# A change to a kernel

A Trainium2 kernel in raw Bass. Each change is traced through the code before it is run; then its result is given, and at the end why.

## The inputs

From the reference program:

~~~python
D_MODEL = 1024
BATCH = 1
SEQ = 256
DEPTH = 1
GRID_W = 64
CTX_LEN = 256
HGRN_HEADS = 8
HGRN_EXPAND = 128
HGRN_DIM = HGRN_HEADS * HGRN_EXPAND
HGRN_HEAD_V = HGRN_DIM // HGRN_HEADS
CONV_DIM = D_MODEL
CONV_WIDTH = 31
FFN_DIM = 2816
N_MOD = 9
IN_COLS = 5 * HGRN_DIM + 2 * CONV_DIM
EPS = 1e-6
kernel_name = "hybrid_hgrn2_conformer_dit_block"
_drawn_inputs = setup_inputs
def setup_inputs(seed: int = 0) -> dict:
    key = jax.random.key(seed)
    ks = jax.random.split(key, 32)
    nrm = lambda k, shape, s: jax.random.normal(k, shape, jnp.float32) * s
    D, L = D_MODEL, DEPTH
    lb_base = jnp.linspace(-1.0, 1.0, L + 1, dtype=jnp.float32)[:, None, None]
    return {
        "x": nrm(ks[0], (BATCH, SEQ, D), 1.0),
        "c": nrm(ks[1], (BATCH, D), 1.0),
        "ctx": nrm(ks[2], (BATCH, CTX_LEN, D), 1.0),
        "c_ctx": nrm(ks[3], (D,), 1.0),
        "w_ada": nrm(ks[4], (L, D, N_MOD * D), D ** -0.5),
        "b_ada": nrm(ks[5], (L, N_MOD * D), 0.02),
        "norm_ffn1": 1.0 + nrm(ks[6], (L, D), 0.05),
        "w_ffn1_up": nrm(ks[7], (L, D, 2 * FFN_DIM), D ** -0.5),
        "w_ffn1_down": nrm(ks[8], (L, FFN_DIM, D), FFN_DIM ** -0.5),
        "norm_mix": 1.0 + nrm(ks[9], (L, D), 0.05),
        "w_in": nrm(ks[10], (L, D, IN_COLS), D ** -0.5),
        "lb_logits": lb_base + nrm(ks[11], (L + 1, 2, HGRN_DIM), 0.1),
        "hgrn_norm": 1.0 + nrm(ks[12], (L, HGRN_HEAD_V), 0.05),
        "w_dw": nrm(ks[13], (L, CONV_WIDTH, CONV_DIM), CONV_WIDTH ** -0.5),
        "b_dw": nrm(ks[14], (L, CONV_DIM), 0.02),
        "conv_ln_g": 1.0 + nrm(ks[15], (L, CONV_DIM), 0.05),
        "conv_ln_b": nrm(ks[16], (L, CONV_DIM), 0.02),
        "w_proj_a": nrm(ks[17], (L, HGRN_DIM, D), HGRN_DIM ** -0.5),
        "w_proj_b": nrm(ks[18], (L, CONV_DIM, D), CONV_DIM ** -0.5),
        "w_gate": nrm(ks[19], (L, D, 2 * D), D ** -0.5),
        "b_gate": nrm(ks[20], (L, 2 * D), 0.02),
        "w_o": nrm(ks[21], (L, D, D), D ** -0.5),
        "norm_ffn2": 1.0 + nrm(ks[22], (L, D), 0.05),
        "w_ffn2_up": nrm(ks[23], (L, D, 2 * FFN_DIM), D ** -0.5),
        "w_ffn2_down": nrm(ks[24], (L, FFN_DIM, D), FFN_DIM ** -0.5),
        "final_norm": 1.0 + nrm(ks[25], (D,), 0.05),
    }
def setup_inputs(seed=0):
    import zlib
    import numpy as np
    out = dict(_drawn_inputs(seed))
    spreads = {}
    factors = {'ctx': 8.0,
     'c_ctx': 8.0,
     'norm_mix': 2.928,
     'hgrn_norm': 4.674,
     'b_dw': 8.0,
     'conv_ln_g': 16.849,
     'conv_ln_b': 42.33,
     'b_gate': 8.0,
     'norm_ffn2': 3.007}
    for name, (base, spread) in spreads.items():
        noise = np.random.default_rng([zlib.crc32(name.encode()), seed]).standard_normal(out[name].shape)
        drawn = base * np.exp(spread * noise) if base else spread * noise
        out[name] = __import__('jax').numpy.asarray(drawn.astype(out[name].dtype))
    for name, factor in factors.items():
        out[name] = (out[name] * factor).astype(out[name].dtype)
    return out
~~~

## The kernel

This version passes the check below. Parts that the changes do not touch are left out, as marked.

~~~python
from contextlib import ExitStack
import numpy as np
import concourse.bass as bass
from concourse import mybir
F32 = mybir.dt.float32
F32R = mybir.dt.float32r
U8 = mybir.dt.uint8
ACT = mybir.ActivationFunctionType
ALU = mybir.AluOpType
AX = mybir.AxisListType
P = 128
D = 1024
KC = D // P
T = 256
F = 2816
FC = F // P
# ... lines 17 to 20 left out
ADA = 72
EPS = 1e-6
HG = 4
SUMS = (0, 1, 3, 4)
V_N1, V_NM, V_N2, V_NF = 0, 8, 16, 24
# ... lines 26 to 53 stand in the diff
SPLIT_POOL = (VV, QQ)
def layer(nc, d):
    with ExitStack() as ctx:
        def sem(name):
            return ctx.enter_context(nc.semaphore(name))
        base = (nc.sbuf_base + 31) // 32 * 32
        slab = ctx.enter_context(nc.sbuf_tensor("slab", [P, (nc.sbuf_usable_end - base) // 4 - 16], F32))
        def at(name, shape, offset, dt=F32):
            return nc.alloc_sbuf_tensor_at(name, [P, *shape], dt, offset=base + offset)
        KB = 1024
        h = at("h", [2, KC, T], 0)
        uh = at("uh", [2, KC, T], 16 * KB, F32R)
        ul = at("ul", [2, KC, T], 32 * KB, F32R)
        raw = at("raw", [4, 8, P], 48 * KB)
# ... lines 68 to 73 stand in the diff
        act2_h = at("act2_h", [FC, T], M, F32R)
        act2_l = at("act2_l", [FC, T], M + 22 * KB, F32R)
        q = at("q", [HEADS, T], M)
        khat = at("khat", [2, HG, T], M)
        kdec = at("kdec", [2, HEADS, T], M + 8 * KB)
# ... lines 79 to 99 left out
        hb = at("hb", [KC, T], 0)
        yb = at("yb", [KC, T], 0)
        ga = at("ga", [KC, T], M + 56 * KB)
        ta = at("ta", [2, 512], M + 96 * KB)
# ... lines 104 to 109 stand in the diff
        vecs = at("vecs", [V_END], S0)
        wdw = at("wdw", [TAPS, KC], S0 + 736)
        masks = at("masks", [7, P], S0 + 736, U8)
        mod = at("mod", [ADA, 2], S0 + 1760)
# ... lines 114 to 126 stand in the diff
        ident_in, masks_in, masks_made = sem("ident_in"), sem("masks_in"), sem("masks_made")
        out_sent = sem("out_sent")
# ... lines 129 to 143 stand in the diff
        uf_made, uh_made, ul_made = sem("uf_made"), sem("uh_made"), sem("ul_made")
        out_made = sem("out_made")
        conv_step = sem("conv_step")
        z_step = sem("z_step")
# ... lines 148 to 165 left out
        def lo_wait(eng, n, i=0, per=0):
            a, b = SPLIT_POOL
            if n < a:
                eng.wait_ge(lo_dve, n + 1 + per * i)
            elif n < b:
                eng.wait_ge(lo_pool, n + 1 - a + per * i)
            else:
                eng.wait_ge(lo_dve, n + 1 - (b - a) + per * i)
# ... lines 174 to 211 left out
        def _(sp):
            def load(n, src, k=8, i=0, per=0, shape=None):
                if n >= 4:
                    lo_wait(sp, n - 4, i, per)
                dst = raw[:, n % 4, 0:k]
# ... lines 217 to 237 stand in the diff
                load(GLU + 2 * c + 1, w_in[48 + c])
            for j in range(8):
                load(VV + j, d["w_v"][j // 4, j % 4], 8, shape=2)
            sp.dma_start(ident[:], d["ident"]).then_inc(ident_in, 16)
            sp.dma_start(masks_f[:], d["masks"]).then_inc(masks_in, 16)
# ... lines 243 to 253 left out
            for c in range(KC):
                load(PA + c, d["proj_a"][c])
            for c in range(KC):
                load(WO + c, d["w_o"][c])
# ... lines 258 to 264 stand in the diff
                sp.dma_start(d["out"][c], h[:, 1, c]).then_inc(out_sent, 16)
            sp.wait_ge(out_sent, 16 * KC)
        @block.scalar
        def _(act):
            def hi(n, k=8, i=0, per=0):
                act.wait_ge(raw_in[n % 4], 16 * (n // 4 + 1) + 4 * per * i)
                if n >= 4:
                    act.wait_ge(unit_done, n - 3 + per * i)
                nc.scalar.activation(wh[:, n % 4, 0:k], raw[:, n % 4, 0:k], ACT.Copy).then_inc(hi_made, 1)
            def func(g, dst, src, f, i=0, per=0, unit=0, uper=0, sig=act_made, **kw):
                act.wait_ge(unit_done, unit + 1 + uper * i)
                if g >= 2:
                    act.wait_ge(bank_read, g - 1 + per * i)
                nc.scalar.activation(dst, src, f, **kw).then_inc(sig, 1)
            def square(which, halves, c):
# ... lines 280 to 283 left out
                src = h[:, halves, c]
                dst = ta[:, c % 2, 2 * T - w:2 * T].rearrange("p (a t) -> p a t", t=T)
                nc.scalar.activation(dst, src, ACT.Square).then_inc(sq_made, 1)
            def root(which, a, b, bk=7):
                act.wait_ge(stat_made, which + 1)
                nc.scalar.activation(rstd[:, a:b], ps[:, bk, a:b], ACT.Sqrt, scale=1.0 / D,
                                     bias=eps[:]).then_inc(rms_made, 1)
            def u_hi(which, halves, c):
                act.wait_ge(uf_made, 8 * which + c + 1)
                w = T * (halves.stop - halves.start)
# ... lines 294 to 325 stand in the diff
                ks = ahead(units, after)
# ... lines 327 to 336 stand in the diff
            root(2, 0, T, 5)
            for c in range(KC):
                hi(GLU + 2 * c + 2)
                hi(GLU + 2 * c + 3)
# ... lines 341 to 343 left out
            for c in range(2):
                for j in range(4):
                    hi(VV + 4 * c + j + 2)
                act.wait_ge(unit_done, VV + 4 * c + 4)
# ... lines 348 to 354 left out
            def state_copy(j):
                act.wait_ge(state_ps, j + 1)
                nc.scalar.activation(state[:, j], ps[:, 5, 0:2 * P].rearrange("p (a e) -> p a e", a=2), ACT.Copy,
                                     scale=-1.0).then_inc(state_made, 1)
            for j in range(8):
# ... lines 360 to 365 left out
                nc.scalar.activation(tb[:, j % 2], ps[:, 4], ACT.Copy).then_inc(turned_read, 1)
# ... lines 367 to 371 left out
                if j == 6:
                    act.wait_ge(ln_ps, 2)
                    nc.scalar.activation(rstd[:, T:2 * T], ps[:, 7, 0:T], ACT.Sqrt, scale=1.0 / D,
                                         bias=eps[:]).then_inc(ln_act, 1)
# ... lines 376 to 397 left out
            def z_act(c):
# ... lines 399 to 401 left out
                nc.scalar.activation(tb[:, c % 2, 0:T], hb[:, c], ACT.Sigmoid, scale=vecs[:, V_LNG + c:V_LNG + c + 1],
                                     bias=vecs[:, V_LNB + c:V_LNB + c + 1]).then_inc(zs_made, 1)
# ... lines 404 to 411 left out
            for j in range(8):
                hi(GA + j + 2)
                g = G_GA + j
                func(g, ta[:, j % 2, 0:T], ps[:, bank(g), 0:T], ACT.Sigmoid, unit=GA + j,
                     bias=vecs[:, V_BGATE + j:V_BGATE + j + 1])
# ... lines 417 to 424 left out
            def o_root(b):
# ... lines 426 to 428 left out
                nc.scalar.activation(orms[:].rearrange("p (a h) t -> p a (h t)", a=2),
                                     ps[:, 6 - 2 * b:8 - 2 * b], ACT.Sqrt, scale=1.0 / P,
                                     bias=eps[:]).then_inc(orms_made, 1)
            def o_hi(b):
                act.wait_ge(of_made, b + 1)
                nc.scalar.activation(ozh[:, HG * b:HG * b + HG], onorm[:], ACT.Copy).then_inc(ozh_made, 1)
            tasks = {2: [(o_square, 0)], 3: [(o_root, 0)], 4: [(o_hi, 0), (o_square, 1)], 5: [(o_root, 1)],
                     6: [(o_hi, 1)]}
            for c in range(KC):
# ... lines 438 to 440 left out
                func(g, ta[:, c % 2, 0:T], ps[:, bank(g), 0:T], ACT.Sigmoid, unit=PB + 2 * c + 1,
                     bias=vecs[:, V_BGATE + 8 + c:V_BGATE + 9 + c])
# ... lines 443 to 446 left out
            for c in range(KC):
                hi(PA + c + 2)
                act.wait_ge(yf_made, c + 1)
                nc.scalar.activation(yh[:, c], tb[:, c % 2, 0:T], ACT.Copy).then_inc(yh_made, 1)
            nc.scalar.preload_act_table(ACT.Sqrt)
            for c in range(KC):
                hi(WO + c + 2)
                act.wait_ge(bank_read, G_WO + c + 1)
                square(3, lat, c)
            root(3, T, 2 * T)
            for c in range(KC):
# ... lines 458 to 466 stand in the diff
            nc.gpsimd.memset(ones[:], 1.0).then_inc(ready, 1)
            nc.gpsimd.memset(eps[:], EPS).then_inc(ready, 1)
            pool.wait_ge(unit_done, GLU)
            nc.gpsimd.memset(glu[:, :, 0:PAD], 0.0)
            nc.gpsimd.memset(glu[:, :, PAD + T:GLUW], 0.0).then_inc(ready, 1)
            nc.gpsimd.memset(dec[:, 0, :, T - 1:T], 1.0)
            nc.gpsimd.memset(dec[:, 1, :, 0:1], 1.0).then_inc(ready, 1)
            for n in range(*SPLIT_POOL):
                pool.wait_ge(hi_made, n + 1)
                nc.gpsimd.tensor_tensor(wl[:, n % 4], raw[:, n % 4], wh[:, n % 4].bitcast(F32),
                                        ALU.subtract).then_inc(lo_pool, 1)
# ... lines 478 to 481 left out
            for level in range(1, 8):
                m = 1 << (level - 1)
                for gr in range(2):
# ... lines 485 to 493 left out
                    nc.gpsimd.tensor_tensor(x, x, tk, ALU.mult).then_inc(k_up[gr], 1)
                    even, odd, dst = tot_halves(gr, m)
                    nc.gpsimd.tensor_tensor(dst, even, odd, ALU.mult).then_inc(tot_up[gr], 1)
        @block.vector
        def _(dve):
            links = [0]
            def link(ins):
                links[0] += 1
                ins.then_inc(chain, 1)
                dve.wait_ge(chain, links[0])
            def lo(n, k=8, i=0, per=0):
                dve.wait_ge(hi_made, n + 1 + per * i)
                nc.vector.tensor_tensor(wl[:, n % 4, 0:k], raw[:, n % 4, 0:k], wh[:, n % 4, 0:k].bitcast(F32),
# ... lines 507 to 532 stand in the diff
                dve.wait_ge(sq_made, n + 1)
                if c:
                    dve.wait_ge(ssq_made, n)
                    nc.vector.tensor_tensor(ssq[:, a:b], ssq[:, a:b], ta[:, c % 2, a:b], ALU.add).then_inc(ssq_made, 1)
                else:
                    nc.vector.tensor_copy(ssq[:, a:b], ta[:, 0, a:b]).then_inc(ssq_made, 1)
            def invert(which, a, b):
                dve.wait_ge(rms_made, which + 1)
                nc.vector.reciprocal(rstd[:, a:b], rstd[:, a:b]).then_inc(rstd_made, 1)
                dve.wait_ge(rstd_made, which + 1)
# ... lines 543 to 546 left out
            def u_lo(which, halves, c):
                w = T * (halves.stop - halves.start)
                dve.wait_ge(uh_made, 8 * which + c + 1)
                nc.vector.tensor_tensor(ul[:, halves, c], tb[:, c % 2, 2 * T - w:2 * T].rearrange(
                    "p (a t) -> p a t", t=T), uh[:, halves, c].bitcast(F32), ALU.subtract).then_inc(ul_made, 1)
            def normed(which, s, c, sc, shift):
                n = 8 * which + c
                nc.vector.tensor_tensor(ta[:, c % 2, T:2 * T], h[:, s, c], rstd[:, s * T:s * T + T],
                                        ALU.mult).then_inc(t_made, 1)
# ... lines 556 to 573 stand in the diff
                if c < KC:
                    if c >= 2:
                        dve.wait_ge(ul_made, c - 1)
                    affine(0, c, 0, t_first[:, 0, c], 0, 0)
# ... lines 578 to 589 stand in the diff
                                            ALU.mult).then_inc(bank_read, 1)
                    dve.wait_ge(bank_read, g + 1 + 2 * i)
                    j = js + j0 + s
                    at_j = j0 + s + 2 * i
                    hj = ah[:, bass.ds(at_j, 1)] if per else ah[:, at_j:at_j + 1]
                    lj = al[:, bass.ds(at_j, 1)] if per else al[:, at_j:at_j + 1]
                    f = tb[:, s, 0:w].unsqueeze(1)
# ... lines 597 to 608 stand in the diff
                units = list(units)
                w = T * (halves.stop - halves.start)
                ks = ahead(units, after)
# ... lines 612 to 624 stand in the diff
                                                       ALU.mult, ALU.add)
# ... lines 626 to 642 stand in the diff
                if c < 7:
                    lo(GLU + 2 * c + 2)
                    lo(GLU + 2 * c + 3)
                normed(2, 0, c, 1, 3)
                g = G_GLU + c
                dve.wait_ge(act_made, acts(g))
                nc.vector.tensor_tensor(glu[:, c, PAD:PAD + T], ps[:, bank(g), 0:T], ta[:, c % 2, 0:T],
                                        ALU.mult).then_inc(bank_read, 1)
# ... lines 651 to 653 left out
            def convolve(count):
                for _ in range(count):
# ... lines 656 to 658 left out
                    src = glu[:, c, tap:tap + T]
# ... lines 660 to 675 left out
            for j in range(16):
# ... lines 677 to 682 left out
                nc.vector.tensor_scalar(f, ta[:, j % 2, 0:T], oml, lb, ALU.mult, ALU.add).then_inc(z_step, 1)
                fl = tot1[gr][:, 1 - way, hl]
                nc.vector.tensor_scalar(fl, ta[:, j % 2, T:2 * T], oml, lb, ALU.mult, ALU.add).then_inc(bank_read, 1)
                dve.wait_ge(z_step, 3 * j + 1)
                if way == 0:
                    dst, src = dec[:, 0, j % 2, T - 2::-1], f[:, T - 1:0:-1]
                else:
                    dst, src = dec[:, 1, j % 2, 1:T], f[:, 0:T - 1]
                nc.vector.tensor_tensor_scan(dst, src, src, 1.0, ALU.mult, ALU.bypass).then_inc(z_step, 1)
# ... lines 692 to 784 left out
            for j in range(8):
# ... lines 786 to 788 left out
                nc.vector.tensor_copy(ga[:, j], ta[:, j % 2, 0:T]).then_inc(bank_read, 1)
                scan_step()
                z_dve(j)
            def o_dve(b):
# ... lines 793 to 797 left out
                nc.vector.scalar_tensor_tensor(onorm[:], onorm[:], col(V_HN), gout[:, HG * b:HG * b + HG],
                                               ALU.mult, ALU.mult).then_inc(of_made, 1)
            def o_lo(b):
                dve.wait_ge(ozh_made, b + 1)
                nc.vector.tensor_tensor(ozl[:, HG * b:HG * b + HG], onorm[:],
                                        ozh[:, HG * b:HG * b + HG].bitcast(F32), ALU.subtract).then_inc(ozl_made, 1)
            tasks = {3: (o_dve, 0), 4: (o_lo, 0), 5: (o_dve, 1), 6: (o_lo, 1)}
            for c in range(KC):
# ... lines 806 to 809 left out
                nc.vector.tensor_tensor(yb[:, c], ps[:, bank(g) + 1, 0:T], ta[:, c % 2, 0:T], ALU.mult).then_inc(bank_read, 1)
# ... lines 811 to 815 left out
            for c in range(KC):
                lo(PA + c + 2)
                g = G_PA + c
                dve.wait_ge(unit_done, PA + c + 1)
                nc.vector.tensor_tensor(tb[:, c % 2, 0:T], ps[:, bank(g), 0:T], ga[:, c], ALU.mult).then_inc(bank_read, 1)
                dve.wait_ge(bank_read, g + 1)
                nc.vector.tensor_tensor(tb[:, c % 2, 0:T], tb[:, c % 2, 0:T], yb[:, c], ALU.add).then_inc(yf_made, 1)
                dve.wait_ge(yh_made, c + 1)
                nc.vector.tensor_tensor(yl[:, c], tb[:, c % 2, 0:T], yh[:, c].bitcast(F32),
                                        ALU.subtract).then_inc(yl_made, 1)
            for c in range(KC):
                lo(WO + c + 2)
                g = G_WO + c
                dve.wait_ge(unit_done, WO + c + 1)
                nc.vector.scalar_tensor_tensor(h[:, 1, c], ps[:, bank(g), 0:T], mod[:, 40 + c, 1:2], h[:, 1, c],
                                               ALU.mult, ALU.add).then_inc(bank_read, 1)
# ... lines 832 to 834 left out
            invert(3, T, 2 * T)
            for c in range(KC + 1):
                if c < KC:
                    normed(3, 1, c, 2, 6)
# ... lines 839 to 846 stand in the diff
                                               ALU.mult, ALU.mult).then_inc(out_made, 1)
        @block.tensor
        def _(pe):
            def three(out, w_hi, w_lo, x_hi, x_lo, start, stop):
# ... lines 851 to 853 left out
            def unit(n, out, xs, k0=0, k=8, start=True, stop=True, i=0, per=0, need=None):
                lo_wait(pe, n, i, per)
                for j in range(k):
                    if need is not None:
                        pe.wait_ge(ul_made, need + j + 1)
                    x = three(out, wh[:, n % 4, j], wl[:, n % 4, j], *xs(k0 + j),
                              start=start and j == 0, stop=stop and j == k - 1)
                x.then_inc(unit_done, 1)
            def free(g, i=0, per=0):
                if g >= 2:
                    pe.wait_ge(bank_read, g - 1 + per * i)
            def out512(b):
# ... lines 866 to 915 stand in the diff
                g = G_GLU + c
                free(g)
                unit(GLU + 2 * c, ps[:, bank(g), 0:T], u_lat, need=8 if c == 0 else None)
                unit(GLU + 2 * c + 1, ps[:, bank(g) + 1, 0:T], u_lat)
            pe.wait_ge(ul_made, 24)
            for c in range(2):
                pe.wait_ge(bank_read, G_GLU if c == 0 else G_V)
                for j in range(4):
                    n = VV + 4 * c + j
                    lo_wait(pe, n)
# ... lines 926 to 934 left out
                    x.then_inc(unit_done, 1)
# ... lines 936 to 1053 left out
            for c in range(KC):
                g = G_WO + c
                free(g)
                if c == 0:
                    pe.wait_ge(yl_made, 8)
                unit(WO + c, ps[:, bank(g), 0:T], lambda k: (yh[:, k], yl[:, k]))
# ... lines 1060 to 1067 stand in the diff
    k, n = w.shape
    return np.ascontiguousarray(w.reshape(k // P, P, n // P, P).transpose(2, 1, 0, 3))
def _columns(x):
    return x.reshape(-1, P).T
def kernel(**inputs):
# ... lines 1073 to 1088 left out
    arrays = {
        "x": tokens(a["x"][0]),
        "ctx": tokens(a["ctx"][0]),
        "cvec": np.stack([_columns(a["c_ctx"]), _columns(a["c"][0])], axis=2),
        "vecs": np.concatenate(
            [_columns(a[n].reshape(-1)) for n in ("norm_ffn1", "norm_mix", "norm_ffn2", "final_norm", "b_ada",
                                                  "b_gate", "lb_logits", "hgrn_norm", "b_dw", "conv_ln_g",
                                                  "conv_ln_b")], axis=1),
# ... lines 1097 to 1103 stand in the diff
        "w_v": w_in[:, 3 * D:4 * D].reshape(4, 2, P, 2, 512).transpose(3, 0, 2, 1, 4),
        "gate": _units(a["w_gate"][0]),
        "proj_a": _units(a["w_proj_a"][0]),
        "proj_b": _units(a["w_proj_b"][0]),
        "w_o": _units(a["w_o"][0]),
# ... lines 1109 to 1118 left out
~~~

## The check

Each version is built for the chip and then run in the instruction-level simulator with its race detector on. The run must end, and the outputs must be finite and agree with the reference within bounds. A version can fail by a data race, a semaphore race, a deadlock, NaN or inf, wrong values, a read of memory that it has not written, or a refusal by the build. The simulator fills memory that was never written with NaN and refuses most reads of bytes that still belong to an earlier tile.

## Change 1, to the kernel above

~~~diff
--- before.py
+++ after.py
@@ -26,28 +26,22 @@
 V_BADA, V_BGATE, V_LB, V_HN = 32, 104, 120, 152
 V_BDW, V_LNG, V_LNB, V_END = 153, 161, 169, 177
 UP1, DOWN1, GLU, VV, ZZ, QQ, GO, GA, PB, PA, WO, UP2, DOWN2, UNITS = (
-    16, 104, 140, 156, 164, 180, 188, 196, 204, 220, 228, 236, 280, 304)
+    0, 44, 68, 84, 92, 108, 116, 124, 132, 148, 156, 164, 208, 232)
 (G_UP1, G_DOWN1, G_GLU, G_V, G_Z, G_Q, G_GO, G_GA, G_PB, G_PA, G_WO, G_UP2, G_DOWN2) = (
     0, 22, 30, 38, 40, 56, 64, 72, 80, 88, 96, 104, 126)
 DOWN_K = (8, 8, 6)
 ADA_FIRST = 16
 ADA_UP = 44
-def down1_units():
-    a = ADA_FIRST + ADA_UP
+ADA_BOTH = 24
+def down_units():
     for c in range(KC):
         k0 = 0
         for k in DOWN_K:
             yield c, k0, k
             k0 += k
-        for _ in range(2 if c % 2 else 1):
-            yield None, a, KC
-            a += 1
-def down2_units():
-    for c in range(KC):
-        k0 = 0
-        for k in DOWN_K:
-            yield c, k0, k
-            k0 += k
+def ada_beside(c):
+    a = ADA_FIRST + ADA_UP + c + c // 2
+    return range(a, a + 1 + c % 2)
 def ahead(units, after):
     ks = [k for _, _, k in units] + after
     return ks[2:len(units) + 2]
@@ -68,6 +62,9 @@
         wh = at("wh", [4, 8, P], 64 * KB, F32R)
         wl = at("wl", [4, 8, P], 80 * KB, F32R)
         M = 96 * KB
+        cb = at("cb", [2, D], M + 16 * KB)
+        ada0 = at("ada0", [ADA_FIRST, KC, P], M + 24 * KB)
+        ada_raw = at("ada_raw", [2, D], M + 88 * KB)
         t_first = at("t_first", [2, KC, T], M)
         act_h = at("act_h", [FC, 2, T], M, F32R)
         act_l = at("act_l", [FC, 2, T], M + 44 * KB, F32R)
@@ -104,6 +101,7 @@
         tb = at("tb", [2, 512], M + 100 * KB)
         ssq = at("ssq", [512], M + 104 * KB)
         rstd = at("rstd", [512], M + 106 * KB)
+        junk = at("junk", [D], M + 104 * KB)
         tot4 = at("tot4", [2, 2, HG, T // 4], M + 104 * KB)
         osq = at("osq", [HG, T], M + 104 * KB)
         S0 = M + 108 * KB
@@ -114,13 +112,13 @@
         ones = at("ones", [P], S0 + 2336)
         cvec = at("cvec", [KC, 2], S0 + 2848)
         csil = at("csil", [KC, 2], S0 + 2912)
-        cc = at("cc", [KC, 2, 2], S0 + 3712, F32R)
+        dots = at("dots", [12, 2], S0 + 3712)
         scale = at("scale", [3, KC, 2], S0 + 2976)
         half_gate = at("half_gate", [2, KC, 2], S0 + 3168)
         lbt = at("lbt", [6, 16], S0 + 3296)
         eps = at("eps", [1], S0 + 3680)
         ps = ctx.enter_context(nc.psum_tensor("ps", [P, 8, 512], F32))
-        dummy = slab
+        csil_all = ps[:, 4:8].rearrange("p (x k) n -> p x (k n)", x=2)
         raw_in = [sem(f"raw_in{i}") for i in range(4)]
         small_in = sem("small_in")
         x_in = sem("x_in")
@@ -129,15 +127,18 @@
         hi_made = sem("hi_made")
         lo_dve, lo_pool = sem("lo_dve"), sem("lo_pool")
         unit_done = sem("unit_done")
-        ada_done = sem("ada_done")
+        ada0_in, ada_in = sem("ada0_in"), [sem("ada_in0"), sem("ada_in1")]
+        ada0_done = sem("ada0_done")
+        dot_both, dot_made = sem("dot_both"), sem("dot_made")
+        dots_read = sem("dots_read")
+        cb_in, csil_ps = sem("cb_in"), sem("csil_ps")
         bank_read = sem("bank_read")
         act_made = sem("act_made")
         acth_made, actl_made = sem("acth_made"), sem("actl_made")
         ready = sem("ready")
-        csil_made, cc_hi, cc_lo = sem("csil_made"), sem("cc_hi"), sem("cc_lo")
+        csil_made = sem("csil_made")
         exp_made = sem("exp_made")
         chain = sem("chain")
-        mod_made = sem("mod_made")
         sq_made, ssq_made = sem("sq_made"), sem("ssq_made")
         stat_made, rms_made, rstd_made = sem("stat_made"), sem("rms_made"), sem("rstd_made")
         t_made, tf_made = sem("t_made"), sem("tf_made")
@@ -217,21 +218,42 @@
                 if shape:
                     dst = dst.rearrange("p k c -> p (k c)").rearrange("p (a b) -> p a b", a=shape)
                 sp.dma_start(dst, src).then_inc(raw_in[n % 4], 16)
+            def load_first(a, n):
+                sp.dma_start(ada0[:, a:a + n], d["ada0"][:, a:a + n]).then_inc(ada0_in, 16)
             sp.dma_start(cvec[:], d["cvec"]).then_inc(small_in, 16)
+            load_first(0, 1)
+            load_first(1, 1)
+            load_first(2, 2)
+            sp.dma_start(h[:, 0], d["ctx"]).then_inc(x_in, 16)
+            load_first(4, 2)
+            sp.dma_start(h[:, 1], d["x"]).then_inc(x_in, 16)
+            for a in range(6, ADA_FIRST, 2):
+                load_first(a, 2)
             sp.dma_start(vecs[:], d["vecs"]).then_inc(small_in, 16)
             sp.dma_start(wdw[:], d["wdw"]).then_inc(small_in, 16)
-            sp.dma_start(h[:, 0], d["ctx"]).then_inc(x_in, 16)
-            sp.dma_start(h[:, 1], d["x"]).then_inc(x_in, 16)
-            for a in range(ADA_FIRST):
-                load(a, d["ada"][a])
+            for s in range(4):
+                load(UP1 + s, d["up1"][s])
+            c_rows = bass.AP(d["c_rows"].tensor, d["c_rows"].offset, [[0, P], [1, 2 * D]])
+            sp.dma_start(cb[:].rearrange("p x n -> p (x n)"), c_rows).then_inc(cb_in, 16)
+            def load_ada(a, src, i=0, per=0):
+                if a >= 2:
+                    sp.wait_ge(dot_made, a - 1 + per * i)
+                elif a == 0:
+                    sp.wait_ge(uh_made, KC)
+                sp.dma_start(ada_raw[:, a % 2], src).then_inc(ada_in[a % 2], 16)
             def one(t, at):
                 return t[bass.ds(at, 1)].rearrange("o p k c -> (o p) k c")
-            with sp.Fori(0, 11) as i:
+            for s in range(4):
+                load_ada(s, d["ada"][s])
+            with sp.Fori(0, 10) as i:
                 for s in range(4):
-                    load(UP1 + 2 * s, one(d["up1"], 4 * i + s), i=i, per=8)
-                    load(UP1 + 2 * s + 1, one(d["ada"], 4 * i + (ADA_FIRST + s)), i=i, per=8)
-            for n, (c, k0, k) in enumerate(down1_units(), DOWN1):
-                load(n, d["ada"][k0] if c is None else d["down1"][c, :, k0:k0 + k], k)
+                    load(UP1 + 4 + s, one(d["up1"], 4 * i + (4 + s)), i=i, per=4)
+                    load_ada(4 + s, d["ada"][bass.ds(4 * i + (4 + s), 1)].rearrange("o p n -> (o p) n"), i, 4)
+            for n, (c, k0, k) in enumerate(down_units(), DOWN1):
+                load(n, d["down1"][c, :, k0:k0 + k], k)
+                if k0 == 0:
+                    for a in ada_beside(c):
+                        load_ada(a - ADA_FIRST, d["ada"][a - ADA_FIRST])
             w_in = d["w_in"]
             for c in range(KC):
                 load(GLU + 2 * c, w_in[40 + c])
@@ -258,7 +280,7 @@
             with sp.Fori(0, 11) as i:
                 for s in range(4):
                     load(UP2 + s, one(d["up2"], 4 * i + s), i=i, per=4)
-            for n, (c, k0, k) in enumerate(down2_units(), DOWN2):
+            for n, (c, k0, k) in enumerate(down_units(), DOWN2):
                 load(n, d["down2"][c, :, k0:k0 + k], k)
             for c in range(KC):
                 sp.wait_ge(out_made, c + 1)
@@ -294,32 +316,33 @@
                 nc.scalar.activation(uh[:, halves, c], tb[:, c % 2, 2 * T - w:2 * T].rearrange(
                     "p (a t) -> p a t", t=T), ACT.Copy).then_inc(uh_made, 1)
             both, con, lat = slice(0, 2), slice(0, 1), slice(1, 2)
-            act.wait_ge(small_in, 48)
-            act.wait_ge(chain, 2)
-            nc.scalar.activation(lbt[:, 1:3], lbt[:, 1:3], ACT.Exp).then_inc(exp_made, 1)
+            nc.scalar.preload_act_table(ACT.Silu)
+            act.wait_ge(small_in, 16)
             nc.scalar.activation(csil[:], cvec[:], ACT.Silu).then_inc(csil_made, 1)
-            act.wait_ge(csil_made, 1)
-            nc.scalar.activation(cc[:, :, 0], csil[:], ACT.Copy).then_inc(cc_hi, 1)
             nc.scalar.preload_act_table(ACT.Sqrt)
             act.wait_ge(ready, 2)
             act.wait_ge(x_in, 32)
             for c in range(KC):
                 square(0, both, c)
-                hi(c)
-            root(0, 0, 2 * T)
-            for c in range(KC, ADA_FIRST + 2):
-                hi(c)
+            root(0, 0, 2 * T, 1)
+            act.wait_ge(chain, 2)
+            nc.scalar.activation(lbt[:, 1:3], lbt[:, 1:3], ACT.Exp).then_inc(exp_made, 1)
+            hi(UP1)
+            hi(UP1 + 1)
+            nc.scalar.preload_act_table(ACT.Silu)
             for c in range(KC):
                 u_hi(0, both, c)
-            nc.scalar.preload_act_table(ACT.Silu)
-            def up_body(first, g0, i, per, w, stride):
+            act.wait_ge(cb_in, 16)
+            for x in range(2):
+                nc.scalar.activation(csil_all[:, x], cb[:, x], ACT.Silu).then_inc(csil_ps, 1)
+            def up_body(first, g0, i, per, w):
                 for s in range(2):
-                    for e in range(2 * stride):
-                        hi(first + 2 * stride * s + e + 2, i=i, per=per)
-                    func(g0 + s, ta[:, s, 0:w], ps[:, 2 * s, 0:w], ACT.Silu, i, 2, first + stride * (2 * s + 1), per)
-            up_body(UP1, G_UP1, 0, 0, 512, 2)
+                    for e in range(2):
+                        hi(first + 2 * s + e + 2, i=i, per=per)
+                    func(g0 + s, ta[:, s, 0:w], ps[:, 2 * s, 0:w], ACT.Silu, i, 2, first + 2 * s + 1, per)
+            up_body(UP1, G_UP1, 0, 0, 512)
             with act.Fori(0, 10) as i:
-                up_body(UP1 + 8, G_UP1 + 2, i, 8, 512, 2)
+                up_body(UP1 + 4, G_UP1 + 2, i, 4, 512)
             nc.scalar.preload_act_table(ACT.Sqrt)
             def down_body(first, units, after, g0, which, halves):
                 units = list(units)
@@ -327,10 +350,10 @@
                 for e, (c, k0, k) in enumerate(units):
                     if e < len(ks):
                         hi(first + e + 2, ks[e])
-                    if c is not None and k0 + k == FC:
+                    if k0 + k == FC:
                         act.wait_ge(bank_read, g0 + c + 1)
                         square(which, halves, c)
-            down_body(DOWN1, down1_units(), [8, 8], G_DOWN1, 1, both)
+            down_body(DOWN1, down_units(), [8, 8], G_DOWN1, 1, both)
             root(1, T, 2 * T)
             for c in range(KC):
                 u_hi(1, lat, c)
@@ -458,9 +481,9 @@
                 u_hi(3, lat, c)
             nc.scalar.preload_act_table(ACT.Silu)
             with act.Fori(0, 11) as i:
-                up_body(UP2, G_UP2, i, 4, T, 1)
+                up_body(UP2, G_UP2, i, 4, T)
             nc.scalar.preload_act_table(ACT.Sqrt)
-            down_body(DOWN2, down2_units(), [], G_DOWN2, 4, lat)
+            down_body(DOWN2, down_units(), [], G_DOWN2, 4, lat)
             root(4, T, 2 * T)
         @block.gpsimd
         def _(pool):
@@ -507,26 +530,37 @@
                                         ALU.subtract).then_inc(lo_dve, 1)
             def col(o):
                 return vecs[:, o:o + 1]
-            dve.wait_ge(small_in, 48)
-            l0, l1 = vecs[:, V_LB:V_LB + 16], vecs[:, V_LB + 16:V_LB + 32]
-            link(nc.vector.tensor_tensor(lbt[:, 0], l0, l1, ALU.max))
-            nc.vector.tensor_tensor(lbt[:, 1], l0, lbt[:, 0], ALU.subtract)
-            link(nc.vector.tensor_tensor(lbt[:, 2], l1, lbt[:, 0], ALU.subtract))
-            dve.wait_ge(exp_made, 1)
-            link(nc.vector.tensor_tensor(lbt[:, 3], lbt[:, 1], lbt[:, 2], ALU.add))
-            link(nc.vector.reciprocal(lbt[:, 0], lbt[:, 3]))
-            link(nc.vector.tensor_tensor(lbt[:, 4], lbt[:, 1], lbt[:, 0], ALU.mult))
-            link(nc.vector.tensor_scalar(lbt[:, 5], lbt[:, 4], -1.0, 1.0, ALU.mult, ALU.add))
-            def modulation(a, b, bk):
-                src = ps[:, bk, 0:4 * (b - a)].rearrange("p (a x t) -> p a x t", x=2, t=2)
-                bias = vecs[:, V_BADA + a:V_BADA + b].unsqueeze(2).to_broadcast([P, b - a, 2])
-                link(nc.vector.tensor_tensor(mod[:, a:b], src[:, :, 0], bias, ALU.add))
-                link(nc.vector.tensor_tensor(mod[:, a:b], src[:, :, 1], mod[:, a:b], ALU.add))
-            def gain(which, m, norm):
-                g = vecs[:, norm:norm + 8].unsqueeze(2).to_broadcast([P, KC, 2])
-                link(nc.vector.scalar_tensor_tensor(scale[:, which], mod[:, 8 * m:8 * m + 8], 1.0, g, ALU.add, ALU.mult))
-            def half(which, m):
-                link(nc.vector.tensor_scalar(half_gate[:, which], mod[:, 8 * m:8 * m + 8], 0.5, None, ALU.mult))
+            def gain(which, m, norm, w=0):
+                g = vecs[:, norm:norm + 8].unsqueeze(2).to_broadcast([P, KC, 2 - w])
+                link(nc.vector.scalar_tensor_tensor(scale[:, which, :, w:2], mod[:, 8 * m:8 * m + 8, w:2], 1.0, g,
+                                                    ALU.add, ALU.mult))
+            def half(which, m, w=0):
+                link(nc.vector.tensor_scalar(half_gate[:, which, :, w:2], mod[:, 8 * m:8 * m + 8, w:2], 0.5, None,
+                                             ALU.mult))
+            def dot(a, slot, ways, i=0, per=0):
+                dve.wait_ge(ada_in[a % 2], 16 * (a // 2 + 1) + 8 * per * i)
+                if a:
+                    dve.wait_ge(dot_made, a + per * i)
+                src = ada_raw[:, a % 2]
+                if ways == 2:
+                    nc.vector.tensor_tensor_reduce(out=junk[:], in0=src, in1=csil_all[:, 0], scale=1.0, scalar=0.0,
+                                                   op0=ALU.mult, op1=ALU.add,
+                                                   accum_out=dots[:, slot, 0:1]).then_inc(dot_both, 1)
+                    dve.wait_ge(dot_both, a + 1 + per * i)
+                nc.vector.tensor_tensor_reduce(out=src, in0=src, in1=csil_all[:, 1], scale=1.0, scalar=0.0,
+                                               op0=ALU.mult, op1=ALU.add,
+                                               accum_out=dots[:, slot, 1:2]).then_inc(dot_made, 1)
+            def add_bias(a, n, ways, i=0, per=0, k=0):
+                dve.wait_ge(dot_made, a + n + per * i)
+                if per:
+                    to = mod[:, bass.ds(per * i + (ADA_FIRST + a), n), 2 - ways:2]
+                    bias = vecs[:, bass.ds(per * i + (V_BADA + ADA_FIRST + a), n)]
+                else:
+                    to = mod[:, ADA_FIRST + a:ADA_FIRST + a + n, 2 - ways:2]
+                    bias = vecs[:, V_BADA + ADA_FIRST + a:V_BADA + ADA_FIRST + a + n]
+                nc.vector.tensor_tensor(to, dots[:, 0:n, 2 - ways:2], bias.unsqueeze(2).to_broadcast([P, n, ways]),
+                                        ALU.add).then_inc(dots_read, 1)
+                dve.wait_ge(dots_read, k + 1 + i)
             def add_squares(which, w, c):
                 n = 8 * SUMS.index(which) + c
                 a, b = 2 * T - w, 2 * T
@@ -556,18 +590,28 @@
                 dve.wait_ge(t_made, n - 8 + 1)
                 affine(which, c, s, ta[:, c % 2, T:2 * T], sc, shift).then_inc(uf_made, 1)
             both, con, lat = slice(0, 2), slice(0, 1), slice(1, 2)
-            dve.wait_ge(cc_hi, 1)
-            nc.vector.tensor_tensor(cc[:, :, 1], csil[:], cc[:, :, 0].bitcast(F32), ALU.subtract).then_inc(cc_lo, 1)
             for c in range(KC):
                 add_squares(0, 2 * T, c)
-                lo(c)
             invert(0, 0, 2 * T)
             for c in range(KC):
                 nc.vector.tensor_tensor(t_first[:, :, c], h[:, :, c], rstd[:].rearrange("p (a t) -> p a t", t=T),
                                         ALU.mult).then_inc(tf_made, 1)
-                lo(KC + c)
-            dve.wait_ge(unit_done, ADA_FIRST)
-            modulation(0, ADA_FIRST, 4)
+            dve.wait_ge(small_in, 48)
+            l0, l1 = vecs[:, V_LB:V_LB + 16], vecs[:, V_LB + 16:V_LB + 32]
+            link(nc.vector.tensor_tensor(lbt[:, 0], l0, l1, ALU.max))
+            nc.vector.tensor_tensor(lbt[:, 1], l0, lbt[:, 0], ALU.subtract)
+            link(nc.vector.tensor_tensor(lbt[:, 2], l1, lbt[:, 0], ALU.subtract))
+            lo(UP1)
+            lo(UP1 + 1)
+            dve.wait_ge(exp_made, 1)
+            link(nc.vector.tensor_tensor(lbt[:, 3], lbt[:, 1], lbt[:, 2], ALU.add))
+            link(nc.vector.reciprocal(lbt[:, 0], lbt[:, 3]))
+            link(nc.vector.tensor_tensor(lbt[:, 4], lbt[:, 1], lbt[:, 0], ALU.mult))
+            link(nc.vector.tensor_scalar(lbt[:, 5], lbt[:, 4], -1.0, 1.0, ALU.mult, ALU.add))
+            dve.wait_ge(ada0_done, ADA_FIRST)
+            bias = vecs[:, V_BADA:V_BADA + ADA_FIRST].unsqueeze(2).to_broadcast([P, ADA_FIRST, 2])
+            link(nc.vector.tensor_tensor(mod[:, 0:ADA_FIRST], ps[:, 0, 0:2 * ADA_FIRST].rearrange(
+                "p (a t) -> p a t", t=2), bias, ALU.add))
             gain(0, 1, V_N1)
             dve.wait_ge(tf_made, KC)
             for c in range(KC + 1):
@@ -578,12 +622,10 @@
                     affine(0, c, 1, t_first[:, 1, c], 0, 0).then_inc(uf_made, 1)
                 if c:
                     u_lo(0, both, c - 1)
-                if c in (1, 2):
-                    lo(UP1 + c - 1)
-            def up_body(first, g0, j0, i, per, w, ah, al, js, stride):
+            def up_body(first, g0, j0, i, per, w, ah, al, js, after=None):
                 for s in range(2):
-                    for e in range(2 * stride):
-                        lo(first + 2 * stride * s + e + 2, i=i, per=per)
+                    for e in range(2):
+                        lo(first + 2 * s + e + 2, i=i, per=per)
                     g = g0 + s
                     dve.wait_ge(act_made, acts(g) + 2 * i)
                     nc.vector.tensor_tensor(tb[:, s, 0:w], ta[:, s, 0:w], ps[:, 2 * s + 1, 0:w],
@@ -597,12 +639,22 @@
                     nc.vector.tensor_copy(hj, f).then_inc(acth_made, 1)
                     dve.wait_ge(acth_made, j + 1 + 2 * i)
                     nc.vector.tensor_tensor(lj, f, hj.bitcast(F32), ALU.subtract).then_inc(actl_made, 1)
+                    if after:
+                        after(s)
             ah, al = (x[:].rearrange("p f a t -> p f (a t)") for x in (act_h, act_l))
-            up_body(UP1, G_UP1, 0, 0, 0, 512, ah, al, 0, 2)
-            with dve.Fori(0, 10) as i:
-                up_body(UP1 + 8, G_UP1 + 2, 2, i, 8, 512, ah, al, 0, 2)
-            dve.wait_ge(unit_done, DOWN1)
-            modulation(ADA_FIRST, ADA_FIRST + ADA_UP, 5)
+            def dots_beside(a, k, ways, i=0, per=0):
+                def after(s):
+                    dot(a + 2 * s, 2 * s, ways, i, per)
+                    dot(a + 2 * s + 1, 2 * s + 1, ways, i, per)
+                    if s:
+                        add_bias(a, 4, ways, i, per, k)
+                return after
+            dve.wait_ge(csil_ps, 2)
+            up_body(UP1, G_UP1, 0, 0, 0, 512, ah, al, 0, dots_beside(0, 0, 2))
+            with dve.Fori(0, 5) as i:
+                up_body(UP1 + 4, G_UP1 + 2, 2, i, 4, 512, ah, al, 0, dots_beside(4, 1, 2, i, 4))
+            with dve.Fori(0, 5) as i:
+                up_body(UP1 + 24, G_UP1 + 12, 12, i, 4, 512, ah, al, 0, dots_beside(24, 6, 1, i, 4))
             half(0, 2)
             gain(1, 4, V_NM)
             def down_body(first, units, after, g0, gates, which, halves):
@@ -612,13 +664,15 @@
                 for e in range(len(units)):
                     if e < len(ks):
                         lo(first + e + 2, ks[e])
-                    down_epilogue(first, units, e, g0, gates, which, halves, w)
+                    c, k0, k = units[e]
+                    if k0 + k == FC:
+                        down_epilogue(c, first + e, g0, gates, which, halves, w)
+                        if g0 == G_DOWN1:
+                            for a in ada_beside(c):
+                                dot(a - ADA_FIRST, a - ADA_FIRST - ADA_UP, 1)
                 add_squares(which, w, KC - 1)
-            def down_epilogue(first, units, e, g0, gates, which, halves, w):
-                c, k0, k = units[e]
-                if c is None or k0 + k < FC:
-                    return
-                dve.wait_ge(unit_done, first + e + 1)
+            def down_epilogue(c, n, g0, gates, which, halves, w):
+                dve.wait_ge(unit_done, n + 1)
                 for j, s in enumerate(range(halves.start, halves.stop)):
                     x = nc.vector.scalar_tensor_tensor(h[:, s, c], ps[:, bank(g0 + c), j * T:j * T + T],
                                                        half_gate[:, gates, c, s:s + 1], h[:, s, c],
@@ -626,17 +680,16 @@
                 x.then_inc(bank_read, 1)
                 if c:
                     add_squares(which, w, c - 1)
-            down_body(DOWN1, down1_units(), [8, 8], G_DOWN1, 0, 1, both)
+            down_body(DOWN1, down_units(), [8, 8], G_DOWN1, 0, 1, both)
             invert(1, T, 2 * T)
             for c in range(KC + 1):
                 if c < KC:
                     normed(1, 1, c, 1, 3)
                 if c:
                     u_lo(1, lat, c - 1)
-            dve.wait_ge(unit_done, GLU)
-            modulation(ADA_FIRST + ADA_UP, ADA, 6)
-            gain(2, 7, V_N2)
-            half(1, 8)
+            add_bias(ADA_UP, ADA - ADA_FIRST - ADA_UP, 1, k=11)
+            gain(2, 7, V_N2, 1)
+            half(1, 8, 1)
             invert(2, 0, T)
             dve.wait_ge(ready, 4)
             for c in range(KC):
@@ -839,8 +892,8 @@
                 if c:
                     u_lo(3, lat, c - 1)
             with dve.Fori(0, 11) as i:
-                up_body(UP2, G_UP2, 0, i, 4, T, act2_h, act2_l, 22, 1)
-            down_body(DOWN2, down2_units(), [], G_DOWN2, 1, 4, lat)
+                up_body(UP2, G_UP2, 0, i, 4, T, act2_h, act2_l, 22)
+            down_body(DOWN2, down_units(), [], G_DOWN2, 1, 4, lat)
             invert(4, T, 2 * T)
             for c in range(KC):
                 nc.vector.scalar_tensor_tensor(h[:, 1, c], h[:, 1, c], col(V_NF + c), rstd[:, T:2 * T],
@@ -866,50 +919,40 @@
                 return ps[:, b].rearrange("p (a t) -> p a t", a=2)
             u_both = lambda k: (uh[:, :, k], ul[:, :, k])
             u_lat = lambda k: (uh[:, 1, k], ul[:, 1, k])
-            def ada(n, bk, col, i=0, per=0):
-                lo_wait(pe, n, i, per)
-                def cols(w):
-                    return ps[:, bk, bass.ds(col + 2 * per * i, w)] if per else ps[:, bk, col:col + w]
-                for k in range(KC):
-                    nc.tensor.matmul(cols(4), wh[:, n % 4, k], cc[:, k].rearrange("p x t -> p (x t)"),
-                                     start=(k == 0), stop=False)
-                    x = nc.tensor.matmul(cols(2), wl[:, n % 4, k], cc[:, k, 0], start=False, stop=(k == KC - 1))
-                x.then_inc(unit_done, 1)
             def statistics(which, a, b, bk=7):
                 if which != 2:
                     pe.wait_ge(ssq_made, 8 * SUMS.index(which) + 8)
                 nc.tensor.matmul(ps[:, bk, a:b], ones[:], ssq[:, a:b], start=True, stop=True).then_inc(stat_made, 1)
-            pe.wait_ge(cc_lo, 1)
+            pe.wait_ge(csil_made, 1)
             pe.wait_ge(ready, 1)
             for a in range(ADA_FIRST):
-                if a == 6:
-                    statistics(0, 0, 2 * T)
-                ada(a, 4, 4 * a)
-            def up_body(first, g0, i, per, w, stride, xs, need=None):
+                if a == 11:
+                    statistics(0, 0, 2 * T, 1)
+                pe.wait_ge(ada0_in, 16 * (a + 1 if a < 2 else a // 2 + 2))
+                for k in range(KC):
+                    x = nc.tensor.matmul(ps[:, 0, 2 * a:2 * a + 2], ada0[:, a, k], csil[:, k], start=(k == 0),
+                                         stop=(k == KC - 1))
+                x.then_inc(ada0_done, 1)
+            def up_body(first, g0, i, per, w, xs, need=None):
                 for s in range(2):
                     g = g0 + s
                     free(g, i, 2)
                     for e in range(2):
                         b = 2 * s + e
-                        n = first + stride * b
-                        unit(n, out512(b) if w == 512 else ps[:, b, 0:w], xs, i=i, per=per,
+                        unit(first + b, out512(b) if w == 512 else ps[:, b, 0:w], xs, i=i, per=per,
                              need=need if b == 0 else None)
-                        if stride == 2:
-                            ada(n + 1, 5, 2 * (n - UP1), i, per)
-            up_body(UP1, G_UP1, 0, 0, 512, 2, u_both, need=0)
+            up_body(UP1, G_UP1, 0, 0, 512, u_both, need=0)
             with pe.Fori(0, 10) as i:
-                up_body(UP1 + 8, G_UP1 + 2, i, 8, 512, 2, u_both)
+                up_body(UP1 + 4, G_UP1 + 2, i, 4, 512, u_both)
             def down_body(first, units, g0, js, xs, view):
                 for n, (c, k0, k) in enumerate(units, first):
-                    if c is None:
-                        ada(n, 6, 4 * (k0 - ADA_FIRST - ADA_UP))
-                        continue
                     if k0 == 0:
                         free(g0 + c)
                     if c == 0:
                         pe.wait_ge(actl_made, js + k0 + k)
                     unit(n, view(bank(g0 + c)), xs, k0, k, start=(k0 == 0), stop=(k0 + k == FC))
-            down_body(DOWN1, down1_units(), G_DOWN1, 0, lambda k: (act_h[:, k], act_l[:, k]), out512)
+            down_body(DOWN1, down_units(), G_DOWN1, 0, lambda k: (act_h[:, k], act_l[:, k]), out512)
+            pe.wait_ge(dot_made, ADA - ADA_FIRST)
             statistics(1, T, 2 * T)
             statistics(2, 0, T, 5)
             for c in range(KC):
@@ -1060,8 +1103,8 @@
             statistics(3, T, 2 * T)
             pe.wait_ge(ul_made, 32)
             with pe.Fori(0, 11) as i:
-                up_body(UP2, G_UP2, i, 4, T, 1, u_lat)
-            down_body(DOWN2, down2_units(), G_DOWN2, 22, lambda k: (act2_h[:, k], act2_l[:, k]),
+                up_body(UP2, G_UP2, i, 4, T, u_lat)
+            down_body(DOWN2, down_units(), G_DOWN2, 22, lambda k: (act2_h[:, k], act2_l[:, k]),
                       lambda b: ps[:, b, 0:T])
             statistics(4, T, 2 * T)
 def _units(w):
@@ -1097,7 +1140,9 @@
         "wdw": a["w_dw"][0].reshape(TAPS, KC, P).transpose(2, 0, 1),
         "masks": masks,
         "ident": np.eye(P, dtype=np.float32),
-        "ada": _units(a["w_ada"][0]),
+        "c_rows": np.stack([a["c_ctx"], a["c"][0]]),
+        "ada0": _units(a["w_ada"][0][:, :ADA_FIRST * P]).transpose(1, 0, 2, 3),
+        "ada": a["w_ada"][0][:, ADA_FIRST * P:].T.reshape(ADA - ADA_FIRST, P, D),
         "up1": pairs(a["w_ffn1_up"][0]),
         "down1": _units(a["w_ffn1_down"][0]),
         "w_in": _units(w_in),
~~~

### Trace

1. The diff, in order.
 - Unit constants: UP1=0, DOWN1=44, GLU=68, UNITS=232. `down_units` replaces two generators, and `ada_beside(c)` yields 1 or 2 blocks.
 - New tiles: `cb` at M+16K, `ada0` at M+24K, `ada_raw` at M+88K, `junk` at M+104K, `dots` at S0+3712. `csil_all` covers PSUM banks 4-7.
 - New semaphores: `ada0_in`, `ada_in[2]`, `ada0_done`, `dot_both`, `dot_made`, `dots_read`, `cb_in`, `csil_ps`.
 - SP: `load_first`, `load_ada`, and a loop of 10 trips that interleaves `load` with `load_ada`.
 - ACT: Silu of `cvec` after `small_in` 16, root 0 from bank 1, Silu of `cb` into banks 4-7, `up_body` without stride.
 - DVE: `dot`, `add_bias`, `up_body(..., after)`, two loops of 5 trips, dots in `down_epilogue`'s caller, `add_bias` of 12 at the end.
 - PE: `ada` removed, `ada0` matmuls into bank 0, statistics 0 in bank 1, `wait_ge(dot_made, ADA - ADA_FIRST)` before statistics 1.
 - Host arrays: `c_rows`, `ada0`, `ada` transposed.

2. Constants. UP1 has 44 units, so DOWN1=44. 8*3=24 gives GLU=68, 16 gives VV=84, and UP2=164 plus 44 gives 208, plus 24 gives 232. For `ada_beside`, c=0 gives 60; c=1 gives 61,62; c=2 gives 63; c=7 gives 70,71. That is 12 blocks, ending at ADA=72. The numbering agrees.

3. Tiles. `t_first` takes M..M+16K, `cb` 8 KiB to M+24K, `ada0` 16*8*128*4 = 64 KiB to M+88K, and `ada_raw` 8 KiB to M+96K, where `ta` begins. Could `act_h`/`act_l` (M..M+88K) overwrite `cb` or `ada0` too early? DVE has waited on `ada0_done` 16 and `csil_ps` 2 before its first `up_body`. Both readers are finished, so this closes.

4. `junk` is 4 KiB over `ssq` and `rstd`. Only the `ways == 2` dots, a=0..23, write it. `rstd`'s last earlier reader is the `t_first` multiply, waited by `tf_made` KC. The dots in DOWN1 use `ways` 1 and leave `junk` alone while `add_squares` fills `ssq`. No overlap in time.

5. PSUM. `csil_all[:, 0]` is banks 4-5 and `[:, 1]` is banks 6-7. UP1 writes `2 * s + e`, banks 0-3. Statistics 1 writes bank 7 and statistics 2 bank 5, and PE first waits `dot_made` 56. A dot takes one SBUF and one PSUM input; the Trainium skill's PSUM page allows VectorE at most one PSUM tensor input. Bank 0 is read for `mod` before `ul_made`, which the first UP1 unit needs. `bank` itself is among the left-out lines.

6. Early DMA counts. `load_first` issues nine DMAs on `ada0_in` without waits between them, and PE waits for 16, 32, 48 and so on. Likewise ACT waits `small_in` 16 while `vecs` and `wdw` add to the same semaphore. Can other increments meet these waits? The Trainium skill's DMA page says completion is not FIFO per issuing engine, and that two in-flight DMAs sharing a semaphore can let a wait pass early. The matmul on `ada0[:, 0]` could therefore start before block 0 has landed. This is a possible fault; nothing printed orders those completions.

7. The SP loop against the dots. `load_ada` does `sp.wait_ge(dot_made, a - 1 + per * i)` for a>=2. Prologue: a=0 waits `uh_made` 8; a=1 has no wait; a=2 waits `dot_made` 1; a=3 waits 2. Before these, `load(UP1 + s)` has issued units 0-3 only.

 DVE ran `lo(UP1)`, `lo(UP1 + 1)`. Its first `up_body`, s=0, does lo(2) and lo(3), waits `act_made`, then `after(0)` does dot(0) and dot(1). Raw units 2 and 3 are loaded, so these complete, `dot_made`=2, and the SP prologue finishes. No stall there.

8. First trip of SP's Fori, i=0, s=0: `load(UP1 + 4 + s, ...)` is unit 4. It waits for lo of unit 0, which is done. Then `load_ada(4 + s, ..., i, 4)` with a=4 waits `dot_made` >= 4-1 = 3. Only after that does s=1 issue `load` of unit 5.

 Who supplies the third `dot_made`? It is dot(2), from `dot(a + 2 * s, 2 * s, ways, i, per)` with a=0, s=1, that is `after(1)`. What stands before it on DVE? In `up_body`, s=1: `for e in range(2): lo(first + 2 * s + e + 2)` gives lo(4), then lo(5). `lo(5)` does `dve.wait_ge(hi_made, 6)`.

9. `hi_made` 6 is hi(5). On ACT, `up_body` s=1 does hi(4), hi(5), and hi(5) waits `raw_in[1]` >= 16*(5//4+1) = 32. Unit 1's DMA gave 16; the other 16 belong to unit 5, the DMA SP has not issued.

 So SP waits at `load_ada(4)` for dot(2), DVE waits at lo(5) for hi(5), and ACT waits at hi(5) for unit 5's DMA, behind SP's wait. Could something else raise `dot_made`? Only `dot` increments it, on DVE, in program order behind lo(5). Could another queue load unit 5? `load` is called on `sp` alone. The cycle has no exit, and it holds on every schedule.

10. The remaining places, briefly. In DOWN1 each `load_ada` also sits between `load` calls, but those are never reached. The `dots` slots are freed by `add_bias`'s own `dots_read` wait before the next four. `gain(0, ...)` reads both ways of `mod`, all written from bank 0. `half(1, 8, 1)` and `gain(2, 7, V_N2, 1)` use column 1 only, which the one-way dots fill.

11. Weighing. The prefix waits on `ada0_in` and `small_in` come earlier in time, but they depend on DMAs finishing out of order. The cycle of step 9 is certain: SP, ACT and DVE stop in the first trip of UP1 with `dot_made` at 2. The forecast is a deadlock, with a semaphore race as the lesser alternative.

Verdict before the run: it deadlocks (chance of passing: 4 in 100).

### Result

The version failed with a semaphore race.

~~~text
SemaphoreRace: PE (I-3693) waits for semaphore $114 ada0_in >= 16, which can be met by SP (I-115) (incremented it to 16) and also by SP (I-123) (incremented it to 112): on hardware the wait may pass after either.
~~~

## Trying a fix

Step 6 found it. `ada0_in` is $114; PE's wait is `a = 0`'s 16, I-115 likely carries block 0, and I-123's 112 likely is the seventh of nine unordered increments. Here each `ada0` DMA gets its own semaphore. `small_in` slips alike; steps 8-9's cycle needs `load` before `load_ada`.

~~~diff
--- before.py
+++ after.py
@@ -128,5 +128,5 @@
         lo_dve, lo_pool = sem("lo_dve"), sem("lo_pool")
         unit_done = sem("unit_done")
-        ada0_in, ada_in = sem("ada0_in"), [sem("ada_in0"), sem("ada_in1")]
+        ada0_in, ada_in = [sem(f"ada0_in{i}") for i in range(9)], [sem("ada_in0"), sem("ada_in1")]
         ada0_done = sem("ada0_done")
         dot_both, dot_made = sem("dot_both"), sem("dot_made")
@@ -220,5 +220,6 @@
                 sp.dma_start(dst, src).then_inc(raw_in[n % 4], 16)
             def load_first(a, n):
-                sp.dma_start(ada0[:, a:a + n], d["ada0"][:, a:a + n]).then_inc(ada0_in, 16)
+                sp.dma_start(ada0[:, a:a + n], d["ada0"][:, a:a + n]).then_inc(
+                    ada0_in[a if a < 2 else a // 2 + 1], 16)
             sp.dma_start(cvec[:], d["cvec"]).then_inc(small_in, 16)
             load_first(0, 1)
@@ -230,4 +231,5 @@
             for a in range(6, ADA_FIRST, 2):
                 load_first(a, 2)
+            sp.wait_ge(small_in, 16)
             sp.dma_start(vecs[:], d["vecs"]).then_inc(small_in, 16)
             sp.dma_start(wdw[:], d["wdw"]).then_inc(small_in, 16)
@@ -249,8 +251,9 @@
                 for s in range(4):
                     load(UP1 + 4 + s, one(d["up1"], 4 * i + (4 + s)), i=i, per=4)
+                for s in range(4):
                     load_ada(4 + s, d["ada"][bass.ds(4 * i + (4 + s), 1)].rearrange("o p n -> (o p) n"), i, 4)
             for n, (c, k0, k) in enumerate(down_units(), DOWN1):
                 load(n, d["down1"][c, :, k0:k0 + k], k)
-                if k0 == 0:
+                if k0 + k == FC:
                     for a in ada_beside(c):
                         load_ada(a - ADA_FIRST, d["ada"][a - ADA_FIRST])
@@ -929,5 +932,5 @@
                 if a == 11:
                     statistics(0, 0, 2 * T, 1)
-                pe.wait_ge(ada0_in, 16 * (a + 1 if a < 2 else a // 2 + 2))
+                pe.wait_ge(ada0_in[a if a < 2 else a // 2 + 1], 16)
                 for k in range(KC):
                     x = nc.tensor.matmul(ps[:, 0, 2 * a:2 * a + 2], ada0[:, a, k], csil[:, k], start=(k == 0),
~~~

Each `ada0` wait counts its own DMA, and `vecs` follows `cvec`. In UP1, units 4-7 are issued before `load_ada(4)`. In DOWN1, the dot that a `load_ada` awaits needs at most `load(45 + 3 * c)`, now already issued. Eight more semaphores must fit. The main risk is hidden: the pool's memsets wait `unit_done` only, and unprinted tiles may overlie `ada_raw`; values of the dots are also unproven. Chance of passing: 77 in 100.

The patched version failed with a data race.

~~~text
RaceCondition: Single-core race (core 0)
WRITE(dec_76) without proper synchronization with prior op WRITE(ada_raw_57) that updates ada_in0 to 448, but this WRITE only waited on ada_in0 >= 432. The prior op is SDMA packets on HWDGE queue of SP (qSPDynamicHW) engines 0,1,2,3,4,5,6,7,8,9,10,11,12,13,14,15 (#137 on engine 0).
Prior Instruction I-265 :  SP DMACopy wait:S[dot_made]>=53 out=[dt.float32@ada_raw_57_set:[[2048, 128], [1, 1024]]] in=[dt.float32@ada_dram_set+7077888:[[1024, 128], [1, 1024]]] queue=qSPDynamicHW mode=Copy oob_is_err=True cce_op=AluOpType.bypass single_packet=False ant_dge_precooked=True  update:S[ada_in0]+=16
Current Instruction I-1631 :  PL Memset out=[dt.float32@dec_76_set+255:[[1024, 128], [256, 2]]] mode=Const constant=1065353216 
~~~

### A second try, on top of the first

The first fault is gone, and the run passed the places of the cycle; the patch left out a third fault that both hid. The current instruction, I-1631, is the pool's memset of `dec[:, 0, :, T - 1:T]`: offset 255, two elements 256 apart. The prior one, I-265, is `load_ada(54)`: it waits `dot_made` 53, and block 54 is the 28th on `ada_in0`, 28 * 16 = 448. The reported 432 is block 52's count. `dec` therefore shares bytes with `ada_raw`. The pool waits only `unit_done` GLU, which PE reaches without the last dots: `dot(54)` and `dot(55)` follow the last unit's epilogue on DVE. Change 1 put `ada_raw` there and kept the old guard. The pool can wait `dot_made` 56, before all four memsets, so that DMA writes, reads and in-place writes of both slots are over.

~~~diff
--- before.py
+++ after.py
@@ -494,4 +494,5 @@
             nc.gpsimd.memset(eps[:], EPS).then_inc(ready, 1)
             pool.wait_ge(unit_done, GLU)
+            pool.wait_ge(dot_made, ADA - ADA_FIRST)
             nc.gpsimd.memset(glu[:, :, 0:PAD], 0.0)
             nc.gpsimd.memset(glu[:, :, PAD + T:GLUW], 0.0).then_inc(ready, 1)
~~~

Each dot waits its own block's `ada_in` count, and 44 plus 12 dots make 56, so this wait orders every transfer and dot before the memsets. The dots need nothing further from the pool, and DVE's printed `ready` 4 wait comes after them, so no cycle forms. Left are unprinted writers over `ada_raw` on other engines, most likely ordered behind DVE already, and the values of the dots, which no run has yet compared. Chance of passing: 86 in 100.

The patched version passed the check.

The last two versions differ by the pool's wait alone, so the pass bears out that mend; the mends of the first try were only run together, and the patched version was not run on a chip. The patch cures the faults. It adds some ordering: `vecs` and `wdw` wait for `cvec`, and four `up1` loads precede their four `load_ada`. Try 2 puts the wait "before all four memsets", but the message names `dec[:, 0, :, T - 1:T]`; the `glu` pads may wait needlessly. The lines that place `glu` are left out, so this is open.

## Why change 1 failed

The Trainium skill's DMA page gives the rule: completion is not FIFO per issuing engine, and when two DMAs in flight share a semaphore, a wait for part of their total can pass before the earlier one has landed.

Before the change the modulation weights went through `raw_in`, where each reload of a slot waits until its last contents were used, and both waits on `small_in` asked for its full 48.

The data race, reported second, has another rule: a wait that frees memory for new writes has to cover every user of the old bytes. Before the change the modulation weights lay in `raw`, `wh` and `wl`, which share no bytes with `dec`. The change moved the blocks from 16 on into `ada_raw` and their use to DVE, which `unit_done` does not count.

A chip could be harmed by the first fault: by that page PE could multiply weights that had not arrived. This was not run.

The trace in hindsight. Step 6 found the cause, including the wrong matmul operand, and even named `small_in` as the same pattern. Step 11 went wrong: it ranked what step 6 had called "a possible fault" below the later cycle because that cycle "is certain". The assumption was that a race counts only if a schedule shows bad data. The check fails any semaphore race, and the message reports one for a wait that different increments can meet, whatever the order in one run. That wait also comes before any UP1 unit, so it is met first.

The cycle of steps 7 to 9 holds on recount, but no run showed it as a deadlock. Step 10 set DOWN1 aside as never reached, yet the same cycle stood there: `load_ada(44)` waits for dot(42), which stands behind lo(45), and unit 45 was loaded later. The patched version has neither.

Step 3 missed the data race. It asked whether `act_h` and `act_l` could overwrite `cb` or `ada0`, but not which later tiles reuse `ada_raw`, nor which engine writes them first. The lines that place `dec` are left out, but its memset and the pool's wait are printed.

To carry over. When a change puts several DMAs in flight on one semaphore, with nothing that orders them, and a wait asks for less than their full total, treat that wait as a certain semaphore race, and weigh it by how early it stands, not by whether some run would show wrong data. When a change also moves work to another engine, recheck each wait that frees memory: its count may no longer cover that work.
